# A change to a kernel

A Trainium2 kernel in raw Bass. Each change is traced through the code before it is run; then its result is given, and at the end why.

## The inputs

From the reference program:

~~~python
D_MODEL = 1024
BATCH = 1
SEQ = 256
DEPTH = 2
CTX_LEN = 256
GRID_W = 64
N_HEADS = 16
HEAD_DIM = D_MODEL // N_HEADS
D_FF = 2816
N_MIXERS = 2
NA_KH_MAX = 8
NA_KW = 16
NA_QC = 16
NA_KBW = 2 * NA_KW
CONV_W = 3
ROPE_BASE = 10000.0
N_MOD = 9
N_NA_LAYERS = (DEPTH + N_MIXERS - 1) // N_MIXERS
N_CONV_LAYERS = DEPTH // N_MIXERS
DN_ALPHA = (2.0 * DEPTH) ** 0.25
DN_BETA = (8.0 * DEPTH) ** -0.25
LN_EPS = 1e-6
N_META = 16
CHUNK = 128
PAD = CHUNK
ROPE_THETA = 10000.0
EPS = 1e-6
LB_FLOOR = 1e-30
RET_HEADS = 4
RET_DK = 128
RET_DV = 256
HG_HEADS = 8
HG_DK = 128
HG_DV = 128
DA_HEADS = 8
DA_DH = 64
DA_DV = 2 * DA_DH
N_BRANCH = 3
BRANCH_WIDTH = 1024
Q_BLOCK = 128
MASK_VALUE = -1e30
RET_QK_W = RET_HEADS * RET_DK
RET_V_W = RET_HEADS * RET_DV
HG_K_W = HG_HEADS * HG_DK
HG_V_W = HG_HEADS * HG_DV
DA_QK_W = DA_HEADS * 2 * DA_DH
DA_V_W = DA_HEADS * DA_DV
IN_WIDTH = sum(IN_SPLITS)
F32 = jnp.float32
_drawn_inputs = setup_inputs
def setup_inputs(seed=0):
    out = dict(first_inputs(seed))
    for name, value in second_inputs(seed + 1).items():
        if name != "x":
            out[name + "_2"] = value
    return out
def setup_inputs(seed=0):
    import zlib
    import numpy as np
    out = dict(_drawn_inputs(seed))
    spreads = {}
    factors = {'na_rpb': 26.951,
     'hg_lb_2': 13.119,
     'da_subln_g_2': 4.827,
     'norm_ffn_g_2': 2.842,
     'ffn_conv_b_2': 5.51,
     'norm_final_g_2': 8.114}
    for name, (base, spread) in spreads.items():
        noise = np.random.default_rng([zlib.crc32(name.encode()), seed]).standard_normal(out[name].shape)
        drawn = base * np.exp(spread * noise) if base else spread * noise
        out[name] = jnp.asarray(drawn.astype(out[name].dtype))
    for name, factor in factors.items():
        out[name] = (out[name] * factor).astype(out[name].dtype)
    return out
~~~

## The kernel

This version passes the check below. Parts that the changes do not touch are left out, as marked.

~~~python
from contextlib import ExitStack
import math
import numpy as np
import concourse.bass as bass
from concourse import mybir
F32 = mybir.dt.float32
F32R = mybir.dt.float32r
I32 = mybir.dt.int32
ALU = mybir.AluOpType
ACT = mybir.ActivationFunctionType
AX = mybir.AxisListType
P = 128
D = 1024
KT = D // P
F = 2816
FT = F // P
SEQ = 256
CTX = 256
N_META = 16
T1 = SEQ + CTX
T2 = N_META + SEQ
DEPTH = 2
PW = 512
UW = 256
NSLOT = 4
SHALLOW = ((0, 4), (4, 4))
DEEP = ((0, 4), (4, 4), (8, 4), (12, 4), (16, 3), (19, 3))
ADA = DEPTH * 9 * D // PW
# ... lines 29 to 35 stand in the diff
HH = 8
DH = 8
ALPHA = (2.0 * DEPTH) ** 0.25
EPS = 1e-6
IN_W = 13312
TURN = 4
# ... lines 42 to 44 left out
COLS = {}
_at = 0
for _name, _n in (("c", 2 * KT), ("ada_b", DEPTH * 9 * KT), ("ln_g", DEPTH * 3 * KT), ("ln_b", DEPTH * 3 * KT),
                  ("mix_g", DEPTH * KT), ("ffn_g", DEPTH * KT), ("final_g", KT), ("sc_w", 3 * KT),
                  ("conv_w", DEPTH * 3 * 2 * FT), ("conv_b", DEPTH * 2 * FT), ("hg_lb", DEPTH * KT),
                  ("subln", DEPTH), ("lam", DEPTH * 4)):
    COLS[_name] = _at
    _at += _n
NCOL = _at
# ... lines 54 to 90 left out
    for key, dim in (("_r", 128), ("_d", 64)):
# ... lines 92 to 116 left out
def gemm_steps(w):
    steps = []
    def add(name, units, src, layer=0, t0=0, T=SEQ, kch=SHALLOW, unroll=False):
        steps.append(dict(name=name, units=units, src=src, layer=layer, t0=t0, T=T, kch=kch, unroll=unroll))
    def plain(ap, col0=0):
        v = ap.rearrange("(k p) n -> p k n", p=P)
        def src(u, k0, nk):
# ... lines 124 to 127 left out
    def paired(ap, first, second):
        v = ap.rearrange("(k p) n -> p k n", p=P)
        def src(u, k0, nk):
# ... lines 131 to 155 left out
    for layer in range(DEPTH):
        w_in = w["w_in_2"][layer]
        for n, kinds in enumerate(((("store", 4, 0, 0), ("store", 4, 1024, 8), ("gate", 4, 2048, 16)),
# ... lines 159 to 161 left out
            for kind, units, at, tile in kinds:
# ... lines 163 to 168 left out
                steps[-1]["rope"] = {0: {1: (0, 1), 2: (2, 3), 3: (4, 5)}, 1024: {0: (6, 7)},
                                     7168: {u: (2 * u - 2, 2 * u - 1) for u in range(1, 8)}}.get(at, {})
                steps[-1]["values"] = {2048: 0, 6144: 1, 7168: 2}.get(at)
# ... lines 172 to 179 left out
        add("conv", FT, paired(w["w_ffn_in_2"][layer], 0, F), layer, t0=needed(layer), T=T2)
# ... lines 181 to 183 left out
    U, S = 0, 0
    for s in steps:
        s["U0"], s["S0"] = U, S
        U += s["units"]
# ... lines 188 to 199 stand in the diff
    ctx = ExitStack()
    with ctx:
        def sem(name):
            return ctx.enter_context(nc.semaphore(name))
        base = 16512
        arena = nc.sbuf_usable_end - 64
        class Region:
            def __init__(self, at):
                self.at = at
            def take(self, name, shape, dt=F32):
                off = (self.at + 31) // 32 * 32
                size = 4 * int(np.prod(shape[1:]))
                self.at = off + size
                assert self.at <= arena, (name, self.at, arena)
                return nc.alloc_sbuf_tensor_at(name, shape, dt, offset=off)
        R = Region(base)
        raw = R.take("raw", [P, NSLOT, 4, UW])
        high = R.take("high", [P, NSLOT, 4, UW], F32R)
        low = R.take("low", [P, NSLOT, 4, UW], F32R)
        x_at = R.at
        X = R.take("X", [P, KT, T1])
        cols = R.take("cols", [P, NCOL])
# ... lines 222 to 226 left out
        rs_at = (R.at + 31) // 32 * 32
        RS = R.take("RS", [P, 2, T1])
        epsc = R.take("epsc", [P, 2])
        dst = R.take("dst", [P, 4, 4])
        common_end = R.at
        A = Region(common_end)
        XX = A.take("XX", [P, 2, KT, T1], F32R)
        XH, XL = XX[:, 0, :, :], XX[:, 1, :, :]
        xl_at = A.at - 4 * KT * T1
        ACC = Region(xl_at).take("ACC", [P, T1])
        inner = A.at
        GG = A.take("GG", [P, 2, FT, T1], F32R)
        GH, GL = GG[:, 0, :, :], GG[:, 1, :, :]
        GU = Region(inner).take("GU", [P, 4, T1])
        A2 = Region(inner)
        TC = A2.take("TC", [P, KT, T1])
        TQ = A2.take("TQ", [P, KT, T1])
        E1 = Region(A.at)
        e1_at = (A.at + 31) // 32 * 32
        SG = E1.take("SG", [P, 2, T1])
# ... lines 247 to 263 stand in the diff
        NV = A4.take("NV", [P, 4, D])
        NVT = A4.take("NVT", [P, KT, T1])
        TBZ = A4.take("TBZ", [P, NH * 6 * GRID_W + CTX])
        TB = TBZ[:, 0:NH * 6 * GRID_W].rearrange("p (h j c) -> p h j c", j=6, c=GRID_W)
        NT = Region(A4.at - 4 * (NH * 6 * GRID_W + CTX) - 4 * KT * T1)
        SB = NT.take("SB", [P, 4, T1])
        PT = NT.take("PT", [P, 4, T1])
        SB2 = Region(e1_at).take("SB2", [P, 2, T1])
        nst = A4.take("nst", [P, 6, 4])
        A5 = Region(inner + 2 * 4 * FT * T1 // 2)
        UP = A5.take("UP", [P, KT, SEQ + 2])
        CV = A5.take("CV", [P, KT, SEQ])
        A5.at = max(A5.at, e1_end)
        con2 = Region(arena // 32 * 32 - 4 * NC2 - 32).take("con2", [P, NC2])
        B = Region(common_end)
        H = B.take("H", [P, KT, T2])
        NHh = B.take("NHh", [P, KT, T2], F32R)
        nhl_at = B.at
        NHl = B.take("NHl", [P, KT, T2], F32R)
        SQ = Region(nhl_at).take("SQ", [P, KT, T2])
        b_inner = B.at
        Y = B.take("Y", [P, KT, T2])
        oh_at = B.at
        OH = B.take("OH", [P, KT, T2], F32R)
# ... lines 288 to 291 left out
        MI = B.take("MI", [P, 24, T2])
        MJ = B.take("MJ", [P, 8, T2])
        MG = B.take("MG", [P, 8, T2])
        assert B.at <= arena - 4 * NC2 - 96
        QB = Region(oh_at).take("QB", [P, KT, T2])
        QB1 = Region(x_at).take("QB1", [P, KT, T2])
        DEC = Region(x_at).take("DEC", [P, 3 * RH, T2])
        GR1 = Region(x_at + 4 * KT * T2).take("GR1", [P, 6, T2])
        GR2 = Region(con1_at + 4 * P).take("GR2", [P, 2, T2])
        GR = Region(x_at).take("GR", [P, KT, T2])
        AM = Region(ol_at).take("AM", [P, KT, T2])
        B2 = Region(b_inner)
        G2H = B2.take("G2H", [P, FT, T2], F32R)
        G2L = B2.take("G2L", [P, FT, T2], F32R)
        CB = B2.take("CB", [P, 4, T2])
        SG2 = B2.take("SG2", [P, 4, T2])
        assert B2.at <= arena - 4 * NC2 - 96
        TN = Region(b_inner).take("TN", [P, KT, T2])
        PS = ctx.enter_context(nc.psum_tensor("PS", [P, 8, PW], F32))
# ... lines 311 to 315 left out
        s_raw = [sem(f"raw_slot{q}_loaded") for q in range(NSLOT)]
        s_part = [sem(f"ada_slot{q}_loaded") for q in range(len(parts_at))]
        s_raw0 = [sem(f"raw_first_panel{n}_loaded") for n in range(ADA_FIRST)]
        s_high = sem("high_chunks")
# ... lines 320 to 325 stand in the diff
        s_added = sem("high_products_added")
        s_gb = sem("conv_hidden_ready")
        s_hh = sem("hidden_high")
        s_hl = sem("hidden_low")
        s_adarow = sem("ada_row_ready")
# ... lines 331 to 333 left out
        s_adacols = sem("ada_columns_turned")
# ... lines 335 to 350 left out
        s_res = sem("residual_ready")
# ... lines 352 to 372 left out
        def ahead(s, i, p):
            nch = len(s["kch"])
            for c in range(nch):
                S = s["S0"] + 2 * nch * i + nch * p + c + NSLOT
                nk = s["kch"][c + NSLOT][1] if c + NSLOT < nch else 4
                yield S, slot_of(s, p, c), nk, not isinstance(S, int) or S < n_chunks
        def behind(eng, s, split, epilogue, second=None, between=None, after=None, ahead_of=None):
            def two(i, first=False):
                for p in range(2):
# ... lines 382 to 386 left out
                    if first and not p and between:
# ... lines 388 to 397 left out
            if not s.get("begun"):
# ... lines 399 to 405 left out
        def unit_of(S):
            s = next(s for s in reversed(steps) if s["S0"] <= S)
            return s["U0"] + (S - s["S0"]) // len(s["kch"])
        def previous(A):
            return next((B for B in range(A - 1, -1, -1) if part_slot[B] == part_slot[A]), None)
# ... lines 411 to 421 stand in the diff
        def flat(ap):
            return ap.rearrange("p a t -> p (a t)")
        def bc(ap, n):
            return bass.AP(ap.tensor, ap.offset, [ap.ap[0], [0, n], *ap.ap[1:]])
# ... lines 426 to 435 left out
        SUM_BANK, VAR_BANK, COL_BANK, ROW_BANK = 4, 5, 5, 6
        def bank(p, j, n=1):
            return PS[:, 2 * p + j:2 * p + j + n, :]
        def ones_pair(b, src, T, v):
            for k in (2 * v, 2 * v + 1):
                last = nc.tensor.matmul(PS[:, b, 0:T], ones[:], src[:, k, 0:T], start=(k == 0), stop=(k == KT - 1))
# ... lines 442 to 563 left out
        def tail_logs(act, layer, n, half):
# ... lines 565 to 572 left out
            src = PS[:, 2 + 2 * half:4 + 2 * half, :].rearrange("p b (h t) -> p (b h) t", h=2)
# ... lines 574 to 598 left out
        def values_pe(pe, s, n):
            t0, wd = CHUNKS[n]
            src = (MI[:, 8:16, :], MJ, MI[:, 16:24, :])[s["values"]]
# ... lines 602 to 615 left out
        def rope_pe(pe, s, tiles, freed):
            first = rope_first(s)
            rot = cc("rot_d" if s["at"] == 7168 else "rot_r", P)
            pe.wait_ge(s_free, freed)
            for u in tiles:
                if first + u >= 2:
                    pe.wait_ge(s_rope1, first + u - 1)
                nc.tensor.matmul(PS[:, 6 + u % 2, 0:T2], rot, MI[:, u, :], start=True, stop=True).then_inc(s_rot, 1)
        def rope_dve(dve, s, tiles):
            first = rope_first(s)
            sin = cc("sin_d" if s["at"] == 7168 else "sin_r")
            for u in tiles:
                dve.wait_ge(s_rot, first + u + 1)
                if u >= 2:
                    dve.wait_ge(s_rope2, first + u - 1)
                nc.vector.tensor_tensor(EX[:, u % 2, :], PS[:, 6 + u % 2, 0:T2], sin,
                                        ALU.mult).then_inc(s_rope1, 1)
            for u in tiles:
                dve.wait_ge(s_rope1, first + u + 1)
                dve.wait_ge(s_ropec, first + u + 1)
                nc.vector.tensor_tensor(MI[:, u, :], MI[:, u, :], EX[:, u % 2, :], ALU.add).then_inc(s_rope2, 1)
        def rope_pool(pool, s, n):
            first = rope_first(s)
            cos = cc("cos_d" if s["at"] == 7168 else "cos_r")
            for u in range(n):
                pool.wait_ge(s_rot, first + u + 1)
# ... lines 642 to 836 left out
        def da_act(act, layer, early_split, early_gate):
# ... lines 838 to 846 left out
            for t in range(DU + 7):
# ... lines 848 to 876 left out
                if t in DA_FILLS:
                    x = DA_FILLS.index(t)
                    if x % 2:
                        act.wait_ge(s_chunk, merge_step(layer, 2)["S0"] + x + 5)
# ... lines 881 to 1194 left out
        def hg_dve(dve, link, layer, early_split, early_gate):
# ... lines 1196 to 1210 left out
            def pick_level(n, c):
# ... lines 1212 to 1214 left out
                parts = [(c * P, P, PS[:, level_banks(n, c):level_banks(n, c) + 2, :])]
# ... lines 1216 to 1218 left out
                for t0, wd, src in parts:
                    src = src.rearrange("p a (h t) -> p (a h) t", t=wd)
# ... lines 1221 to 1297 left out
        def na_values_act(act, h):
            n, a = divmod(h, 2)
            act.wait_ge(s_nvt, h + 1)
            nc.scalar.copy(NV[:, n, a * PW:(a + 1) * PW], PS[:, SUM_BANK, :]).then_inc(s_nvc, 1)
# ... lines 1302 to 1319 left out
        def na_pe(pe, U_end):
# ... lines 1321 to 1325 left out
            for j in range(NU // 2 + 3):
                if j == 1:
                    pe.wait_ge(s_nvc, KT)
                    pe.wait_ge(s_mod, ADA // TURN)
# ... lines 1330 to 1459 left out
        def rms_act(act, m):
# ... lines 1461 to 1464 left out
            nc.scalar.activation(RS[:, 1, 0:T2], RS[:, 0, 0:T2], ACT.Exp, scale=-0.5).then_inc(s_rrd, 1)
# ... lines 1466 to 1469 left out
        def rms_dve(dve, m, name, layer):
# ... lines 1471 to 1476 left out
            for k in range(KT):
                out = s_rmod if m < 4 else s_modd_final
                nc.vector.scalar_tensor_tensor(TN[:, k, :], H[:, k, :], col(name, layer * KT + k),
                                               RS[:, 1, 0:T2], ALU.mult, ALU.mult).then_inc(out, 1)
# ... lines 1481 to 1486 left out
        def _(sp):
            def ada_src(n, c):
                layer, i = divmod(n, ADA // DEPTH)
                v = w["ada_w"][layer].rearrange("(k p) n -> p k n", p=P)
                return [v[:, 2 * c + x, PW * i:PW * i + PW] for x in range(2)]
            def load(dst, loaded, parts):
                for src, ks, ns in parts:
                    sp.dma_start(dst[:, ks, ns], src).then_inc(loaded, 16)
            def load_ada(dst, loaded, n, c):
                for x, src in enumerate(ada_src(n, c)):
                    d = dst[:, 2 * x:2 * x + 2, :].rearrange("p a n -> p (a n)")
                    sp.dma_start(d, src).then_inc(loaded, 16)
# ... lines 1499 to 1510 stand in the diff
                for c, (k0, nk) in enumerate(s["kch"]):
                    S, slot = S0 + c, slot_of(s, p, c)
                    if not isinstance(S, int) or S >= NSLOT:
                        sp.wait_ge(s_low, S + 1)
                    if not isinstance(S, int) or S:
                        load(raw[:, slot], s_raw[slot], s["src"](u, k0, nk))
                    for A in issued_after(S):
                        load_part(A)
            for n in (0, 2, 1, 3):
                if n == 1:
                    load(raw[:, 0], s_raw[0], steps[0]["src"](0, *SHALLOW[0]))
                for c in range(4):
                    load_ada(raw0[:, 4 * FIRST_PLACE[n] + c], s_raw0[n], n, c)
            for s in steps:
                nch = len(s["kch"])
                if rolled(s):
                    with sp.Fori(0, s["units"] // 2) as i:
                        for p in range(2):
                            load_unit(s, 2 * i + p, p, s["S0"] + nch * (2 * i + p))
                else:
                    for u in range(s["units"]):
                        load_unit(s, u, u % 2, s["S0"] + nch * u)
            sp.wait_ge(s_modd_final, KT)
            sp.dma_start(out_d, TN[:, :, N_META:T2]).then_inc(s_out, 16)
            sp.wait_ge(s_out, 16)
        @block.tensor
        def _(pe):
            for _ in range(4):
                pe.sem_inc(s_chunk, 1)
            norms = rmss = 0
            def ada_part(n, c):
                t, x = divmod(n, TURN)
                if n < ADA_FIRST:
                    src = raw0[:, 4 * FIRST_PLACE[n] + c]
                    if c == 0:
                        pe.wait_ge(s_raw0[n], 128)
                    rows, first, final = ROW_BANK + n % 2, n < 2, n >= 2
                else:
                    A = 4 * (n - ADA_FIRST) + c
                    src = parts_at[part_slot[A]]
                    pe.wait_ge(s_part[part_slot[A]], 32 * part_slot[:A + 1].count(part_slot[A]))
                    if x == 0 and c == 0:
                        pe.wait_ge(s_adarow, max(1, t - 1))
                    rows, first, final = ROW_BANK + t % 2, x == 0, x == TURN - 1
                for y in range(2):
                    k = 2 * c + y
                    h, g = divmod(k, 4)
                    last = nc.tensor.matmul(PS[32 * g:32 * g + 32, rows, :],
                                            SCW[:, k, SC0 - 2 * x:SC0 - 2 * x + 32],
# ... lines 1560 to 1565 stand in the diff
                    pe.wait_ge(s_mod, t)
                else:
                    pe.wait_ge(s_mod0, 1)
                if pairs_done[0]:
                    pe.wait_ge(s_nr1, pairs_done[0])
                turns_done[0] = t + 1
                ada_fold().then_inc(s_adacols, 1)
            def ada_fold():
                for j in range(4):
                    last = nc.tensor.matmul(PS[:, COL_BANK, 2 * TURN * j:2 * TURN * (j + 1)],
                                            adarow[:, j * P:(j + 1) * P], con1[:, C1["fold"]:C1["fold"] + 2 * TURN],
# ... lines 1577 to 1579 left out
            for n in (0, 2, 1, 3):
# ... lines 1581 to 1584 left out
                for c in range(4):
                    ada_part(n, c)
            def early_chunk(s, x):
                u, c = divmod(x, 2)
                S, b = s["S0"] + x, early_bank(s["n"], u)
                pe.wait_ge(s_low, S + 5)
# ... lines 1591 to 1602 left out
                last.then_inc(s_chunk, 1)
            def early_piece(s, i):
# ... lines 1605 to 1607 left out
                pe.wait_ge(s_low, s["S0"] + x + 5)
# ... lines 1609 to 1617 left out
                if j:
                    last.then_inc(s_chunk, 1)
                elif c:
                    last.then_inc(s_filled, 1)
            for n_step, s in enumerate(steps):
# ... lines 1623 to 1635 left out
                def rows_ready(u, c, k_end):
# ... lines 1637 to 1640 left out
                    if len(s["kch"]) > 2:
                        pe.wait_ge(s_hl, s["hid0"] + 2 - FT + k_end)
                    if name == "add" and len(s["kch"]) == 2:
                        pe.wait_ge(s_yl, 2 * s["layer"] + c + 1)
                    if name == "res" and s["r"] == 1 and s["layer"]:
                        pe.wait_ge(s_hl, s["hid0"] + 2 * c)
                def gemm_unit(u, p, S, slot0):
                    kch = s["kch"]
                    for c, (k0, nk) in enumerate(kch):
                        pe.wait_ge(s_low, S + c + 5)
# ... lines 1651 to 1655 left out
                        slot = (slot0 + c) % NSLOT
                        for j in range(2):
                            if isinstance(S, int) and S + c == 0 and j == 1:
                                ada_columns(0)
                            out = bank(p, j)[:, :, t0:T].rearrange("p a n -> p (a n)")
                            for k in range(nk):
                                if name in ("glu", "v", "cgate") and (rolled(s) or not u) and j == 0:
                                    pe.wait_ge(s_xl, KT * norms + k0 + k + 1)
                                if s.get("after_rms") and (rolled(s) or not u) and j == 0 and k % 2 == 0:
                                    pe.wait_ge(s_rxl, 4 * (rmss - 1) + (k0 + k) // 2 + 1)
                                wh = high[:, slot, k, j * P:(j + 1) * P]
                                wl = low[:, slot, k, j * P:(j + 1) * P]
                                xh, xl = mh[:, k0 + k, t0:T], ml[:, k0 + k, t0:T]
                                begin, end = k0 + k == 0, c == len(kch) - 1 and k == nk - 1
                                if wide(s, u):
                                    two = bank(p, j).rearrange("p a (x n) -> p (a x) n", x=2)
                                    both = (XX if mh is XH else GG)[:, :, k0 + k, 0:T]
# ... lines 1673 to 1677 left out
                                        last = nc.tensor.matmul(two, wh, both, start=False, stop=end)
                                    continue
                                nc.tensor.matmul(out, wh, xh, start=begin, stop=False)
                                nc.tensor.matmul(out, wh, xl, start=False, stop=False)
# ... lines 1682 to 1688 stand in the diff
                            na_values_pe(pe, s["halves"][u])
                def sum_pair(v):
                    pe.wait_ge(s_acc, 5 * (norms + 1))
                    nc.tensor.matmul(PS[:, SUM_BANK, 0:T], ones[:], row_acc(T), start=True, stop=False)
# ... lines 1693 to 1695 left out
                if rolled(s):
                    with pe.Fori(0, s["units"] // 2) as i:
                        for p in range(2):
                            gemm_unit(2 * i + p, p, s["S0"] + nch * (2 * i + p), slot_of(s, p, 0))
                else:
                    if s.get("norm") and norms == 0:
                        pe.wait_ge(s_ones, 1)
                    for u in range(s.get("begun", 0), s["units"]):
                        gemm_unit(u, u % 2, s["S0"] + nch * u, slot_of(s, u % 2, 0))
                        if s["U0"] + u - 1 in turn_unit:
                            ada_columns(turn_unit.index(s["U0"] + u - 1))
                        if s.get("at") == 9216 and u == 1:
                            lambda_pe(pe, s["layer"])
                        if s.get("at") == 7168 and u == 0:
                            pe.wait_ge(s_lame, s["layer"] + 1)
                        if s.get("values") is not None and u < 3:
# ... lines 1712 to 1714 left out
                if s.get("norm"):
                    sum_pair(3).then_inc(s_sum, 1)
                    keep_busy(pe, 3)
                    if norms == 0:
                        pe.wait_ge(s_mod, sum(U is None or U + 1 < U_end for U in turn_unit))
# ... lines 1720 to 1759 left out
        def _(act):
            norms = rmss = 0
            def split_high(S, slot, nk):
                act.wait_ge(s_raw[slot], 8 * (S - slot) + 32)
                act.wait_ge(s_chunk, S + 1)
                nc.scalar.copy(high[:, slot, 0:nk, :], raw[:, slot, 0:nk, :]).then_inc(s_high, 1)
# ... lines 1766 to 1778 left out
            def residual_rows(m, T):
                for k in range(KT):
# ... lines 1781 to 1783 left out
                    nc.scalar.activation(dst, TC[:, k, 0:T], ACT.Identity, bias=sm("xb")[:, k:k + 1],
                                         scale=sm("xg")[:, k:k + 1]).then_inc(s_res, 1)
# ... lines 1786 to 1790 left out
            nc.scalar.activation(scf[:, 0:2 * KT], cin, ACT.Sigmoid).then_inc(s_silu, 1)
# ... lines 1792 to 1799 left out
            def early_sigmoid(u, s):
# ... lines 1801 to 1811 left out
                act.wait_ge(s_chunk, s["S0"] + 2 * u + 6)
                nc.scalar.activation(merge_room(s["n"], u), PS[:, b:b + 2, 0:T2], ACT.Sigmoid).then_inc(s_act, 1)
            def early_logits(s):
                b = early_bank(1, 0)
                act.wait_ge(s_chunk, s["S0"] + 6)
                nc.scalar.copy(merge_room(1, 0), PS[:, b:b + 2, 0:T2]).then_inc(s_logits, 1)
            for n_step, s in enumerate(steps):
                name, T = s["name"], s["T"]
                def epilogue(u, p):
                    U = s["U0"] + u
                    done = s["S0"] + len(s["kch"]) * (u + 1) + 4
                    if name == "glu" and wide(s, u):
                        act.wait_ge(s_chunk, done)
                        ps = bank(p, 0, 2).rearrange("p a (x n) -> p a x n", x=2)
                        nc.scalar.copy(gate_sums(p), ps[:, :, 1, :]).then_inc(s_act, 1)
                    elif name == "glu":
                        act.wait_ge(s_hl, s["hid0"] + u + 1)
                        act.wait_ge(s_chunk, done)
                        nc.scalar.activation(SG[:, p:p + 1, 0:T], bank(p, 0)[:, :, 0:T],
                                             ACT.Sigmoid).then_inc(s_act, 1)
                    elif name == "cgate":
                        act.wait_ge(s_chunk, done)
                        act.wait_ge(s_free, U + 1)
                        nc.scalar.copy(SG[:, p:p + 1, 0:T], bank(p, 0)[:, :, 0:T]).then_inc(s_act, 1)
                    elif name in ("gate", "mgate"):
                        act.wait_ge(s_chunk, done)
# ... lines 1838 to 1840 left out
                    elif name == "forget":
                        act.wait_ge(s_chunk, done)
# ... lines 1843 to 1846 left out
                    elif name == "conv":
                        if not isinstance(u, int) or u:
                            conv_high(u - 1, 1 - p)
                        act.wait_ge(s_chunk, done)
# ... lines 1851 to 1859 left out
                def second(u, p):
                    U = s["U0"] + u
                    if name == "glu":
                        act.wait_ge(s_free, U + 3)
                        if wide(s, u):
                            act.wait_ge(s_hl, s["hid0"] + u + 1)
# ... lines 1866 to 1868 left out
                        nc.scalar.copy(GH[:, bass.ds(u, 1), 0:T], SG[:, p:p + 1, 0:T]).then_inc(s_hh, 1)
                    elif name == "bgate":
                        act.wait_ge(s_free, U + 3)
                        nc.scalar.copy(GH[:, bass.ds(2 * u, 2), 0:T],
                                       SG[:, p, :].rearrange("p (a t) -> p a t", a=2)).then_inc(s_hh, 1)
# ... lines 1874 to 1879 left out
                if name == "cgate":
                    act.wait_ge(s_hl, s["hid0"] + 2)
# ... lines 1882 to 1909 left out
                if s.get("norm"):
# ... lines 1911 to 1919 left out
                    nc.scalar.activation(RS[:, 1, 0:T], RS[:, 0, 0:T], ACT.Exp, scale=-0.5).then_inc(s_rdev, 1)
# ... lines 1921 to 1929 left out
                    if norms == 6:
                        act.wait_ge(s_res, 6 * KT + KT)
# ... lines 1932 to 1954 left out
        def _(dve):
            chain = [0]
            def link(ins):
                chain[0] += 1
                ins.then_inc(s_chain, 1)
                dve.wait_ge(s_chain, chain[0])
            norms = rmss = 0
            for _ in range(4):
                dve.sem_inc(s_low, 1)
            for _ in range(2):
                dve.sem_inc(s_free, 1)
            def split_low(S, slot, nk):
# ... lines 1967 to 1972 stand in the diff
                return [mod[:, c, at + x * KT:at + (x + 1) * KT] for x in range(3)]
            def columns(m):
                layer, r = divmod(m, 3)
                ng = layer * 3 + r - 1
# ... lines 1977 to 1982 left out
            def norm_vectors(m):
                if m < 5:
                    dve.wait_ge(s_mod, (6 * (m + 1) + 3) // TURN + 1)
                    columns(m + 1)
                al = ALPHA if m < 5 else 1.0
# ... lines 1988 to 1994 stand in the diff
                for k in range(4 * hf, 4 * hf + 4):
                    for c in range(T // SEQ):
                        t = slice(c * SEQ, (c + 1) * SEQ)
                        last = nc.vector.tensor_scalar(TQ[:, k, t], src[:, k, t], sm("ag", c)[:, k:k + 1],
# ... lines 1999 to 2005 left out
            def scaled(k, T):
                for c in range(T // SEQ):
                    t = slice(c * SEQ, (c + 1) * SEQ)
                    last = nc.vector.scalar_tensor_tensor(TQ[:, k, t], TC[:, k, t], sm("ag", c)[:, k:k + 1],
                                                          RS[:, 1, t], ALU.mult, ALU.mult)
# ... lines 2011 to 2018 left out
            def first_columns(hf):
                k = slice(4 * hf, 4 * hf + 4)
                for c in range(2):
                    shift, scale, _ = vectors(0, c)
                    nc.vector.tensor_scalar(sm("ag", c)[:, k], scale[:, k], 1.0, None, ALU.add)
# ... lines 2024 to 2030 stand in the diff
            def ada_turns(U):
                if U in turn_unit:
                    ada_rows(turn_unit.index(U))
                if U - 1 in turn_unit:
                    ada_modulation(turn_unit.index(U - 1))
            def ada_modulation(t):
                dve.wait_ge(s_adacols, t + 1)
                ada_biased(t, slice(0 if t else 1, TURN, 1 if t else 2)).then_inc(s_mod, 1)
            def ada_biased(t, panels):
                parts = PS[:, COL_BANK, 0:8 * TURN].rearrange("p (j x c) -> p c x j", j=4, c=2)
                at = slice(4 * TURN * t, 4 * TURN * (t + 1))
                bias = col("ada_b", 4 * TURN * t, 4 * TURN).rearrange("p (x j) -> p x j", j=4)
                for c in range(2):
                    dst = mod[:, c, at].rearrange("p (x j) -> p x j", j=4)
                    last = nc.vector.tensor_tensor(dst[:, panels], parts[:, c, panels], bias[:, panels], ALU.add)
# ... lines 2046 to 2048 left out
            nc.vector.memset(SCW[:], 0.0).then_inc(s_sc4, 1)
            dve.wait_ge(s_silu, 1)
            dve.wait_ge(s_sc4, 1)
            cin = cols[:, COLS["c"]:COLS["c"] + 2 * KT].rearrange("p (c k) -> p c k", c=2)
# ... lines 2053 to 2058 stand in the diff
            ada_biased(0, slice(0, TURN, 2)).then_inc(s_mod0, 1)
            dve.wait_ge(s_mod0, 1)
            first_columns(0)
            dve.wait_ge(s_tokens, 48)
            modulated(0, X, T1)
            split_low(0, 0, 4)
            x_low(0, 0, T1)
# ... lines 2066 to 2070 left out
            modulated(1, X, T1)
            x_low(0, 1, T1)
            for S in range(2, NSLOT):
                split_low(S, S, 4)
            def early_low(x, s):
                split_low(s["S0"] + NSLOT + x, x, 4)
# ... lines 2077 to 2083 left out
            for n_step, s in enumerate(steps):
# ... lines 2085 to 2087 left out
                def epilogue(u, p):
                    U = s["U0"] + u
# ... lines 2090 to 2096 left out
                    elif name == "res":
                        dve.wait_ge(s_chunk, done)
                        if u == 0:
                            dve.wait_ge(s_res, KT * (norms + 1))
# ... lines 2101 to 2116 left out
                    elif name in ("q", "k", "v"):
                        dve.wait_ge(s_chunk, done)
# ... lines 2119 to 2124 left out
                    elif name == "cgate":
# ... lines 2126 to 2130 left out
                        for tap in range(3):
                            w_tap = col("sc_w", tap * KT + u)
                            x = UP[:, f, tap:tap + SEQ]
                            if tap == 0:
                                ins = nc.vector.tensor_scalar(CV[:, f, :], x, w_tap, None, ALU.mult)
                            else:
                                ins = nc.vector.scalar_tensor_tensor(CV[:, f, :], x, w_tap, CV[:, f, :],
                                                                     ALU.mult, ALU.add)
                            ins.then_inc(s_mid, 1)
                            dve.wait_ge(s_mid, s["mid0"] + 3 * u + tap + 1)
                    elif name == "bgate":
                        dve.wait_ge(s_chunk, done)
                        dve.wait_ge(s_hl, s["hid0"] + u + 1)
# ... lines 2144 to 2146 left out
                    elif name == "store":
                        dve.wait_ge(s_chunk, done)
# ... lines 2149 to 2161 left out
                    elif name == "branch":
                        dve.wait_ge(s_chunk, done)
# ... lines 2164 to 2171 left out
                    elif name == "add":
                        dve.wait_ge(s_chunk, done)
# ... lines 2174 to 2176 left out
                    elif name == "conv":
                        for j in range(2):
# ... lines 2179 to 2181 left out
                            for tap in (1, 0):
                                sh = 2 - tap
                                c = CB[:, 2 * p + j:2 * p + j + 1, sh:T2]
                                ins = nc.vector.scalar_tensor_tensor(
                                    c, ps[:, :, 0:T2 - sh], col("conv_w", (3 * s["layer"] + tap) * 2 * FT + ft), c,
                                    ALU.mult, ALU.add)
                                if tap == 1:
                                    ins.then_inc(s_mid, 1)
                                    dve.wait_ge(s_mid, s["mid0"] + 4 * u + (1, 3)[j])
                                else:
                                    ins.then_inc(s_mid if j == 0 else s_free, 1)
                def second(u, p):
# ... lines 2194 to 2199 left out
                    elif name == "conv":
# ... lines 2201 to 2204 left out
                        dve.wait_ge(s_hl, s["hid0"] + u + 1)
# ... lines 2206 to 2246 left out
                if s.get("norm"):
# ... lines 2248 to 2257 left out
                    if m < 5:
                        dve.wait_ge(s_mod, (6 * (m + 1) + 5) // TURN + 1)
# ... lines 2260 to 2297 left out
        def _(pool):
            pool.sem_inc(s_hl, 1)
            pool.sem_inc(s_hl, 1)
            pool.dma_start(cols[:], cols_d).then_inc(s_tokens, 16)
# ... lines 2302 to 2306 left out
            for k in range(KT):
                nc.gpsimd.tensor_scalar(X[:, k, :], X[:, k, :], ALPHA, None, ALU.mult).then_inc(s_res, 1)
            pool.dma_start(rpb_skew, bass.AP(rpb_d.tensor, 0, [[0, GRID_W], [RPB_W, NH * 7], [1, RPB_W]])
                           ).then_inc(s_skew_out, 16)
            def hidden_low(s, u, p):
# ... lines 2312 to 2323 left out
                nc.gpsimd.tensor_tensor(out, x, h.bitcast(F32), ALU.subtract).then_inc(s_hl, 1)
            def add_rows(s, n):
                acc = row_acc(s["T"])
                for k in range(1, 6):
# ... lines 2328 to 2331 left out
                    before = X[:, 0, 0:s["T"]] if k == 1 else acc
                    nc.gpsimd.tensor_tensor(acc, before, X[:, k, 0:s["T"]], ALU.add).then_inc(s_acc, 1)
# ... lines 2334 to 2341 left out
            for s in steps:
# ... lines 2343 to 2357 left out
                if s["name"] == "res" and s["layer"] == 0 and s["r"] == 0:
# ... lines 2359 to 2361 left out
                    for j in range(6):
                        pool.wait_ge(s_free, U_end + 3 + j // 2)
                        for rp in range(2):
                            src = bass.AP(rpb_skew.tensor, (1 - rp + j) * RPB_W + GRID_W - 1,
                                          [[NH * 7 * RPB_W - 1, GRID_W], [7 * RPB_W, NH], [1, GRID_W]])
                            pool.dma_start(TB[64 * rp:64 * rp + 64, :, j, :], src).then_inc(s_bias, 16)
# ... lines 2368 to 2383 left out
def kernel(**inputs):
# ... lines 2385 to 2393 left out
    cols = np.concatenate([
# ... lines 2395 to 2413 left out
~~~

## The check

Each version is built for the chip and then run in the instruction-level simulator with its race detector on. The run must end, and the outputs must be finite and agree with the reference within bounds. A version can fail by a data race, a semaphore race, a deadlock, NaN or inf, wrong values, a read of memory that it has not written, or a refusal by the build. The simulator fills memory that was never written with NaN and refuses most reads of bytes that still belong to an earlier tile.

## Change 1, to the kernel above

~~~diff
--- before.py
+++ after.py
@@ -29,7 +29,9 @@
 ADA_FIRST = 4
 FIRST_PLACE = (0, 2, 1, 3)
 ADA_PARTS = 4 * (ADA - ADA_FIRST)
-ADA_HOSTS = ((0, 32, 80), (44, 24, 24), (68, 16, 24))
+ADA_HOSTS = ((2, 16, 32, 4), (18, 11, 16, 1), (30, 11, 16, 1), (46, 9, 16, 1), (56, 9, 16, 1), (66, 9, 16, 1),
+             (76, 8, 16, 2))
+ON_DVE = range(3, 8)
 NH, HD = 16, 64
 GRID_W, GRID_H = 64, SEQ // 64
 RH = 4
@@ -188,12 +190,14 @@
         S += s["units"] * len(s["kch"])
     return steps, S
 def part_hosts():
-    return [S0 + x * n // parts for S0, n, parts in ADA_HOSTS for x in range(parts)]
+    return [S0 + x // group * group * n // parts for S0, n, parts, group in ADA_HOSTS for x in range(parts)]
 HOST = part_hosts()
 def ada_parts(S):
     return [A for A in range(ADA_PARTS) if HOST[A] == S] if isinstance(S, int) else ()
+def turn_of(A):
+    return 1 + A // (4 * TURN)
 def turn_host(t):
-    return HOST[4 * TURN * t - 1]
+    return HOST[4 * TURN * t - 1] + (2 if t in ON_DVE else 0)
 RPB_W = 128
 def two_block_kernel(nc, w, tokens, meta, cols_d, const1_d, const2_d, rpb_d, rpb_skew, out_d):
     steps, n_chunks = gemm_steps(w)
@@ -247,17 +251,28 @@
         SC0 = 2 * (TURN - 1)
         SCW = E1.take("SCW", [P, KT, SC0 + 32])
         adarow = E1.take("adarow", [P, T1])[:]
+        acc2 = E1.take("acc2", [P, PW])[:]
+        ONEW = E1.take("ONEW", [P, 2 * TURN + 31])
+        silu = E1.take("silu", [P, 2 * KT])
         e1_end = E1.at
         A3 = Region(inner)
         raw0 = A3.take("raw0", [P, 4 * ADA_FIRST, 4, UW])
         scf = A3.take("scf", [P, 4 * 2 * KT])
         parts_at = [Region(at).take(f"part{q}", [P, 4, UW]) for q, at in enumerate(
-            [inner + 4 * T1 * f for f in (16, 18, 20, FT + 16, FT + 18, FT + 20)]
-            + [inner + 4 * T1 * 2 * FT - 4 * 4 * UW])]
-        parts_at += [Region(e1_at).take("part_sg", [P, 4, UW]), Region(rs_at).take("part_rs", [P, 4, UW])]
-        TAIL, PSG, PRS = 6, 7, 8
-        part_slot = [A % 6 if A < 80 else (PSG, PRS)[A % 2] if A < 104 else (PSG, TAIL)[A % 2]
-                     for A in range(ADA_PARTS)]
+            [inner + 4 * T1 * f for f in (FT + 20, FT + 18, FT + 16, 20, 18, 16)]
+            + [common_end + 4 * T1 * f for f in (0, 2, 4, 6, KT + 1, KT + 3, KT + 5)]
+            + [inner + 4 * T1 * (2 * FT - 2), inner, inner + 4 * T1 * 2])]
+        ROWS, TAIL, TOP = range(6, 13), 13, (14, 15)
+        def part_room(S):
+            if S < 44:
+                return range(6) if S < 32 else (0, 1, 3, 4) if S < 36 else (0, 3)
+            return ROWS if S < 68 else (TAIL, *TOP)
+        part_slot = []
+        for A in range(ADA_PARTS):
+            used = {q: B for B, q in enumerate(part_slot)}
+            part_slot.append(min(part_room(HOST[A]), key=lambda q: used.get(q, -1)))
+        def ada_acc(t, x):
+            return (acc2, adarow)[x - 2] if x > 1 else (RS if t < 5 else SG)[:, x, :]
         A4 = Region(inner)
         NQ = A4.take("NQ", [P, KT, SEQ])
         NK = A4.take("NK", [P, KT, T1])
@@ -320,6 +335,8 @@
         s_low = sem("low_chunks")
         s_chunk = sem("chunks_multiplied")
         s_ada = sem("ada_parts_multiplied")
+        s_adak = sem("ada_parts_accumulated")
+        s_adasum = sem("ada_panels_summed")
         s_free = sem("units_evacuated")
         s_act = sem("act_epilogue")
         s_mid = sem("dve_epilogue_steps")
@@ -411,11 +428,15 @@
         issue = []
         for A in range(ADA_PARTS):
             before = previous(A)
-            due = HOST[before] + 4 if before is not None else {PSG: 47, PRS: 47, TAIL: 71}.get(part_slot[A], 1)
+            first = 3 + max(0, A - 1) if HOST[A] < 44 else 52 + (HOST[A] - 46) if HOST[A] < 68 else 75
+            due = HOST[before] + 8 if before is not None else first
             issue.append(max([due] + issue[-1:]))
-        assert all(at <= HOST[A] + 4 for A, at in enumerate(issue))
+        assert all(at <= HOST[A] + 8 for A, at in enumerate(issue))
         def issued_after(S):
             return [A for A in range(ADA_PARTS) if issue[A] == S] if isinstance(S, int) else ()
+        sum_after = {turn_host(t): t for t in ON_DVE}
+        def parts_done(A, dve):
+            return sum((turn_of(B) in ON_DVE) == dve for B in range(A + 1)) + (0 if dve else 4 * ADA_FIRST)
         turn_unit = [None] + [unit_of(turn_host(t)) for t in range(1, ADA // TURN)]
         def col(name, n=0, w=1):
             return cols[:, bass.ds(COLS[name] + n, w)]
@@ -1499,12 +1520,17 @@
             def load_part(A):
                 slot, before = part_slot[A], previous(A)
                 if before is not None:
-                    sp.wait_ge(s_ada, 4 * ADA_FIRST + before + 1)
-                elif slot == PSG:
-                    sp.wait_ge(s_hl, FT + 2)
+                    if turn_of(before) in ON_DVE:
+                        sp.wait_ge(s_adak, parts_done(before, True))
+                    else:
+                        sp.wait_ge(s_ada, parts_done(before, False))
+                elif slot in ROWS:
+                    sp.wait_ge(s_chunk, steps[1]["S0"] + 4)
                 elif slot == TAIL:
                     sp.wait_ge(s_chunk, steps[2]["S0"] + 4)
-                elif slot < 3:
+                elif slot in TOP:
+                    sp.wait_ge(s_res, KT + 4)
+                elif slot > 2:
                     sp.wait_ge(s_ada, 4 * ADA_FIRST)
                 load_ada(parts_at[slot], s_part[slot], ADA_FIRST + A // 4, A % 4)
             def load_unit(s, u, p, S0):
@@ -1560,6 +1586,14 @@
                                             src[:, 2 * y:2 * y + 2, :].rearrange("p a n -> p (a n)"),
                                             start=(first and h == 0), stop=(final and h == 1))
                 last.then_inc(s_ada, 1)
+            def ada_sum(t):
+                pe.wait_ge(s_adak, parts_done(4 * TURN * t - 1, True))
+                pe.wait_ge(s_adarow, t - 1)
+                for x in range(TURN):
+                    last = nc.tensor.matmul(PS[32 * x:32 * x + 32, ROW_BANK + t % 2, :],
+                                            ONEW[:, 2 * (TURN - x) - 1:2 * (TURN - x) + 31], ada_acc(t, x),
+                                            start=True, stop=True)
+                last.then_inc(s_adasum, 1)
             def ada_columns(t):
                 pe.wait_ge(s_adarow, t + 1)
                 if t:
@@ -1682,7 +1716,10 @@
                                 last = nc.tensor.matmul(out, wl, xh, start=False, stop=end)
                         last.then_inc(s_chunk, 1)
                         for A in ada_parts(S + c):
-                            ada_part(ADA_FIRST + A // 4, A % 4)
+                            if turn_of(A) not in ON_DVE:
+                                ada_part(ADA_FIRST + A // 4, A % 4)
+                        if isinstance(S, int) and S + c in sum_after:
+                            ada_sum(sum_after[S + c])
                         if not rolled(s) and c == 0 and u in s.get("pairs", ()):
                             na_rope_pe(pe, s["pairs"][u])
                         if not rolled(s) and c == 1 and u in s.get("halves", ()):
@@ -1967,6 +2004,30 @@
                 dve.wait_ge(s_high, S + 1)
                 nc.vector.tensor_tensor(low[:, slot, 0:nk, :], raw[:, slot, 0:nk, :],
                                         high[:, slot, 0:nk, :].bitcast(F32), ALU.subtract).then_inc(s_low, 1)
+                for A in ada_parts(S - NSLOT if isinstance(S, int) else S):
+                    if turn_of(A) in ON_DVE:
+                        ada_accumulate(A)
+            def ada_accumulate(A):
+                t, x, c = turn_of(A), A // 4 % TURN, A % 4
+                slot = part_slot[A]
+                dve.wait_ge(s_part[slot], 32 * part_slot[:A + 1].count(slot))
+                if x == 0 and c == 0 and t - 1 in ON_DVE:
+                    dve.wait_ge(s_adasum, t - ON_DVE[0])
+                if x == 0 and c == 0 and t == 5:
+                    dve.wait_ge(s_hl, FT + 2)
+                if x == 3 and c == 0:
+                    dve.wait_ge(s_adacols, t)
+                for y in range(2):
+                    k = 2 * c + y
+                    src, acc = flat(parts_at[slot][:, 2 * y:2 * y + 2, :]), ada_acc(t, x)
+                    if k == 0:
+                        ins = nc.vector.tensor_scalar(acc, src, silu[:, k:k + 1], None, ALU.mult)
+                    else:
+                        ins = nc.vector.scalar_tensor_tensor(acc, src, silu[:, k:k + 1], acc, ALU.mult, ALU.add)
+                    if y == 0:
+                        link(ins)
+                ins.then_inc(s_adak, 1)
+                dve.wait_ge(s_adak, parts_done(A, True))
             def vectors(m, c):
                 layer, r = divmod(m, 3)
                 at = 9 * KT * layer + 3 * r * KT
@@ -1988,7 +2049,7 @@
                 link(nc.vector.tensor_scalar(sm("xg"), col("ln_g", m * KT, KT), al, None, ALU.mult))
                 link(nc.vector.tensor_scalar(sm("xb"), col("ln_b", m * KT, KT), al, None, ALU.mult))
             def gates(m):
-                for c in range(2 if m < 2 else 1):
+                for c in range(2 if m < 1 else 1):
                     link(nc.vector.tensor_scalar(sm("gate", c), vectors(m, c)[2], 0.5 if m % 3 != 1 else 1.0, None,
                                                  ALU.mult))
             def modulated(hf, src, T):
@@ -2024,7 +2085,10 @@
                     last = nc.vector.tensor_copy(sm("ab", c)[:, k], shift[:, k])
                 link(last)
             def ada_rows(t):
-                dve.wait_ge(s_ada, 4 * TURN * (t + 1))
+                if t in ON_DVE:
+                    dve.wait_ge(s_adasum, t - ON_DVE[0] + 1)
+                else:
+                    dve.wait_ge(s_ada, parts_done(4 * TURN * t - 1, False))
                 if t:
                     dve.wait_ge(s_adacols, t)
                 nc.vector.tensor_copy(adarow, PS[:, ROW_BANK + (t % 2 if t else 1), :]).then_inc(s_adarow, 1)
@@ -2053,6 +2117,9 @@
             sig = scf[:, 0:2 * KT].rearrange("p (c k) -> p c k", c=2)
             for c in range(2):
                 nc.vector.tensor_tensor(SCW[:, :, SC0 + c], cin[:, c, :], sig[:, c, :], ALU.mult).then_inc(s_sc4, 1)
+            link(nc.vector.tensor_tensor(silu[:], cols[:, COLS["c"]:COLS["c"] + 2 * KT], scf[:, 0:2 * KT], ALU.mult))
+            link(nc.vector.memset(ONEW[:], 0.0))
+            link(nc.vector.memset(ONEW[:, 2 * TURN - 1:2 * TURN], 1.0))
             dve.wait_ge(s_ada, 2 * TURN)
             nc.vector.tensor_copy(adarow, PS[:, ROW_BANK, :]).then_inc(s_row0, 1)
             dve.wait_ge(s_col0, 1)
~~~

### Trace

**Step 1. The diff in order.**
- Hosts: seven groups, 32+16+16+16+16+16+16 = 128 parts. `ADA` = 2·9·1024/512 = 36, so `ADA_PARTS` = 4·32 = 128. `ON_DVE` is turns 3 to 7.
- `part_hosts`, `turn_of`, `turn_host`: grouping, plus 2 chunks for DVE turns.
- SBUF: `acc2`, `ONEW`, `silu`; 6+7+3 = 16 part slots with a greedy `part_slot`; `ada_acc` over `RS`, `SG`, `acc2`, `adarow`.
- Semaphores: `s_adak`, `s_adasum`, a longer `s_part`.
- `issue`, `parts_done`, `sum_after`.
- SP: `load_part` waits.
- PE: `ada_sum` into banks 6 and 7; DVE turns skipped by `ada_part`.
- DVE: `ada_accumulate` inside `split_low`; `gates` uses two columns only for m < 1; `ada_rows` waits; setup of `silu` and `ONEW`.

**Step 2. Chunk and unit numbers.** The first step has FT = 22 units of two chunks: chunks 0 to 43, units 0 to 21. The second contracts 22 k-tiles through `DEEP`, six chunks per unit, for 1024/256 = 4 units: chunks 44 to 67, units 22 to 25. The old host group `(44, 24, 24)` agrees with 24 chunks, and the next step starts at 68. Both have integer S, since the old hosts lay in them too.

**Step 3. Hosts and turn ends.** Turn 1 and 2 parts sit at 2, 4, ..., 16. Turn 3 runs 18 to 28, turn 4 30 to 40, turn 5 46 to 54, turn 6 56 to 64, turn 7 66 to 74, turn 8 76 to 83. So `turn_host` gives 8, 16, 30, 42, 56, 66, 76, 83. By `unit_of`, turn 3 is unit 15, turn 4 is unit 21, turn 5 is 22 + (56−44)//6 = unit 24, turn 6 is 22 + (66−44)//6 = unit 25.

**Step 4. Slots 0 to 5.** A part is 4096 bytes, two rows of `GG` (2048 bytes each). Slots 0 to 2 are rows 42, 40, 38; slots 3 to 5 are rows 20, 18, 16. `raw0` is 16·4096 bytes, rows 0 to 31, and `scf` begins at row 32. Is `raw0` overwritten early? Of these six, only slots 3 to 5 touch it, and `elif slot > 2: sp.wait_ge(s_ada, 4 * ADA_FIRST)` closes that. Slots 0 to 2 lie past both.

Against hidden rows: host 31 is read at `split_low(35)`. `ahead` splits chunks 2u+4 and 2u+5 in unit u, so that is unit 15. `GH[16]` is written after `s_free` counts unit 16. Host 40 lands in unit 20 on row 20 or 42; its order against the unit 20 epilogue rests on left-out lines of `behind`.

**Step 5. The `XX` slots.** `XX` has 16 rows; slots cover rows 0-7 and 9-14, and `ACC` is row 15, untouched. The wait `steps[1]["S0"] + 4` = 48 on `s_chunk` means chunk 43 is complete, the last reader of `XX` in the first step. This closes.

**Step 6. The sum matmul.** `ONEW` has 8+31 = 39 columns with a one at column 7. For x = 0 the slice is 7:39, one at output row 0; for x = 3 it is 1:33, one at row 6. Row 2x is context 0's place in the old layout. Accumulators are fp32 in SBUF, legal for PE, and each output is 32 partitions starting at 32x, legal column positions. `start=True` clears one bank by one quadrant, as the Trainium skill's PSUM page says, so the four groups do not clear each other. `silu` columns 0 to 7 are context 0. `silu` and `ONEW` are written and linked before any accumulation.

**Step 7. The DVE chain.** Within a part, y = 0 is linked, and y = 1 is followed by `dve.wait_ge(s_adak, parts_done(A, True))`. Every read-after-write on an accumulator has a wait, as the Vector page requires. Turn 5 first writes `SG` after `s_hl` reaches FT+2 = 24, that is 22 hidden units plus the initial 2.

**Step 8. Does `ada_sum` block?** For turn 5, PE after chunk 56 waits for the part hosted at 54, done in `split_low(58)`. The high split for 58 needs `s_chunk` ≥ 59, which with the initial 4 means chunk 54 complete. PE has passed that, so the sum proceeds.

**Step 9. Does the `adarow` wait block?** The line is `if x == 3 and c == 0: dve.wait_ge(s_adacols, t)`. `ada_columns(n)` increments once per turn, so a count of t means `ada_columns(t-1)` is done. It runs after the unit following `turn_unit[t-1]`.
- t = 3: A = 44, host 18 + 12·11//16 = 26, at `split_low(30)`. `ada_columns(2)` follows unit 9, chunk 19. PE can get there.
- t = 4: host 38, `split_low(42)`; `ada_columns(3)` follows unit 16, chunk 33. Fine.
- t = 5: host 46 + 12·9//16 = 52, `split_low(56)`; `ada_columns(4)` follows unit 22, chunk 49. Fine.
- t = 6: A = 92, host 56 + 6 = 62, `split_low(66)`. `ada_columns(5)` needs U0+u−1 = 24, so it runs after unit 25, whose last chunk is 67.

**Step 10. Turn 6 closely.** At `split_low(66)` the DVE issues the low split and raises `s_low` to 4+67 = 71. It then enters `ada_accumulate(92)` and waits for `s_adacols` ≥ 6. Calls 0 to 4 have given 5; the sixth is `ada_columns(5)`.

PE reaches it only after `gemm_unit(3)` finishes. Chunk 66 needs `s_low` ≥ 66+5 = 71, met. Chunk 67 needs `s_low` ≥ 72, which is `split_low(67)`. That follows `split_low(66)` in the DVE's program, behind the wait. Could the fold come earlier? The only printed call for that turn is `if s["U0"] + u - 1 in turn_unit`, after the whole unit. Nothing else raises `s_low`: its sources are the four initial increments and `split_low`.

So DVE waits on PE's fold of turn 5, and PE waits on DVE's split of chunk 67. No timing changes this.

**Step 11. The remaining turns.** t = 7: host 66+6 = 72, `split_low(76)`; `ada_columns(6)` follows unit 26, chunk 69. That would pass. Turn 8 stays on PE. The `TOP` slots and their `s_res` wait come only after chunk 67 and are not reached.

**Step 12. Loads.** A slot reuse is due at the earlier host plus 8. There SP's raw wait covers the low split at host plus 4, and the `s_adak` wait then covers the read. No earlier block is found.

**Step 13. Weighing.** The host 40 slot order is an unseen detail, and the natural split-then-epilogue order would cover it. The cycle in step 10 is certain on every schedule and is met inside the second step, before any output. The forecast is a deadlock: DVE at `s_adacols` ≥ 6 with 5 given, PE at `s_low` ≥ 72 with 71 given.

Verdict before the run: it deadlocks (chance of passing: 4 in 100).

### Result

The version deadlocked.

~~~text
DeadlockException: Deadlock detected!
simulate(): machine quiescent with 7 timeline(s) still parked — deadlock:
  Core 0: DVE waits for PE, PE waits for DVE.
  The program has branches, so an instruction said to be still to come may never run.
  Core 0: DVE is stuck at I-22189 (TensorScalarPtr, kernel.py:2024): ada_columns_turned (Sem146) is 5 and must be >= 6. PE I-4387 (Matmult, kernel.py:1609) would add 1, but comes 27 instructions after I-4358, where PE is stuck; 3 more instructions would add to it.
  Core 0: PE is stuck at I-4358 (EventSemaphore, just before kernel.py:1593): ada_parts_accumulated (Sem133) is 60 and must be >= 64. DVE I-22191 (TensorScalarPtr, kernel.py:2026) would add 1, but comes 1 instruction after I-22189, where DVE is stuck; 19 more instructions would add to it.
  Core 0: PL is stuck at I-26402 (EventSemaphore, just before kernel.py:2434): units_evacuated (Sem135) is 27 and must be >= 28. DVE I-22231 (TensorScalarPtr, kernel.py:2180) would add 1, but comes 26 instructions after I-22189, where DVE is stuck; 204 more instructions would add to it.
  Core 0: SP is stuck at I-666 (DMACopy, kernel.py:1519): ada_parts_accumulated (Sem133) is 60 and must be >= 61. DVE I-22191 (TensorScalarPtr, kernel.py:2026) would add 1, but comes 1 instruction after I-22189, where DVE is stuck; 19 more instructions would add to it.
  ... the rest is left out
~~~

## Trying a fix

Step 10 found DVE's wait: `s_adacols` is 5, not 6. PE stops earlier than forecast, in `ada_sum(6)` after chunk 66, with `s_adak` 60 of 64. Turn 6's fourth accumulator needs room other than `adarow`; `RS`, unused after turn 4 until the norm, supplies it.

~~~diff
--- before.py
+++ after.py
@@ -273,4 +273,6 @@
             part_slot.append(min(part_room(HOST[A]), key=lambda q: used.get(q, -1)))
         def ada_acc(t, x):
+            if t == 6 and x == 3:
+                return RS[:, 0, :]
             return (acc2, adarow)[x - 2] if x > 1 else (RS if t < 5 else SG)[:, x, :]
         A4 = Region(inner)
@@ -2016,5 +2018,5 @@
                 if x == 0 and c == 0 and t == 5:
                     dve.wait_ge(s_hl, FT + 2)
-                if x == 3 and c == 0:
+                if x == 3 and c == 0 and t != 6:
                     dve.wait_ge(s_adacols, t)
                 for y in range(2):
~~~

DVE can finish turn 6 through `split_low(68)`, bringing `s_adak` to 64. `ada_sum(6)` then releases chunk 67 and fold 5, while `ada_rows(6)` still protects `adarow`. Earlier `s_adasum` waits cover `RS`'s old readers; the norm follows the sum in PE order. No space is added. The main risk is a hidden later fault: turn 7's loads, unit 25's adjacent turns, or a left-out `RS` user. Chance of passing: 71 in 100.

The patched version passed the check.

The pass confirms that `RS` row 0 holds turn 6's fourth accumulator without a race, and that no later fault appears; the patched version was not run on a chip. The patch cures the fault and keeps the change whole: the wait is dropped only where `adarow` is no longer written. It keeps row 0 of `RS` occupied from turn 6's fourth panel until `ada_sum(6)` has read it. The two hunks were tested only together. No other turn needs mending.

## Why change 1 failed

The deciding rule follows from the code: a wait must not need an increment that another engine reaches only after a wait for work queued behind the first wait. The fold that DVE asks for lies, in PE's program, behind a sum that needs parts queued after DVE's wait.

A chip would hang too: the semaphore cycle is in the program, and the Trainium skill's page on debugging hangs names unsatisfiable waits as a usual cause. The passing kernel had no accumulation into `adarow` on DVE, since every part was multiplied on PE.

The trace in hindsight. The forecast of a deadlock was right. Steps 9 and 10 decided it, by DVE's wait and the unit after which the fold runs.

Step 10, "PE waits on DVE's split of chunk 67", and step 13, "PE at `s_low` ≥ 72 with 71 given", are false: PE stops before that wait, in `ada_sum(6)`. Step 8 tested `ada_sum` only for turn 5.

Step 5, "`ACC` is row 15", is false: `xl_at` is `A.at - 4 * KT * T1`, so `ACC` is row 8. The slots skip row 8 as well, so the step's conclusion that `ACC` is untouched stands.

Step 4's host 40 order rested on left-out lines. The patched version keeps those slots, and the simulator reports no fault there.

To carry over. When work that waits for a later fold is moved into another engine's chunk loop, compare for each turn the chunk at which the wait is met with the chunk after which the fold runs, and check every new wait that the folding engine meets before it.
